# A change to a kernel

A Trainium2 kernel in raw Bass. Each change is traced through the code before it is run; then its result is given, and at the end why.

## The inputs

From the reference program:

~~~python
D_MODEL = 1024
BATCH = 1
SEQ = 512
DEPTH = 2
PLE_DIM = 256
N_EVEN = (DEPTH + 1) // 2
N_ODD = DEPTH // 2
RG_WIDTH = 512
RG_BLOCKS = 8
RG_BLOCK = RG_WIDTH // RG_BLOCKS
RG_CONV = 4
RG_C = 8.0
ML_HEADS = 4
ML_HEAD_DIM = 128
ML_WIDTH = ML_HEADS * ML_HEAD_DIM
ML_CONV = 4
ML_CHUNK = 64
HY_IN = 2 * RG_WIDTH + 4 * ML_WIDTH + 2 * ML_HEADS
HY_MIX = RG_WIDTH + ML_WIDTH
AT_HEADS = 16
AT_KV_HEADS = 4
AT_HEAD_DIM = 64
WINDOW = 128
ROPE_THETA = 10000.0
AT_QKV = (AT_HEADS + 2 * AT_KV_HEADS) * AT_HEAD_DIM
FF_DIM = 3 * D_MODEL
FF_CONV = 3
EPS = 1e-6
N_MIXERS = 4
MACARON_W = 0.5
D_FF = 2816
ROPE_BASE = 10000.0
REL_BUCKETS = 32
REL_MAX_DIST = 128
MLA_HEADS = 16
MLA_Q_RANK = 384
MLA_KV_RANK = 256
MLA_NOPE = 64
MLA_ROPE = 32
MLA_V = 64
MLA_Q_BLOCK = 128
RWKV_HEAD = 64
RWKV_HEADS = D_MODEL // RWKV_HEAD
RWKV_DECAY_LORA = 64
RWKV_A_LORA = 64
RWKV_GATE_LORA = 160
RWKV_GN_EPS = 64e-5
MOBA_HEADS = 16
MOBA_HEAD_DIM = D_MODEL // MOBA_HEADS
MOBA_BLOCK = 256
def setup_inputs(seed=0):
    out = dict(first_inputs(seed))
    for name, value in second_inputs(seed + 1).items():
        if name != "x":
            out[name + "_2"] = value
    return out
def setup_inputs(seed=0):
    import zlib
    import numpy as np
    out = dict(_drawn_inputs(seed))
    spreads = {}
    factors = {'norm_ple': 4.528,
     'rg_b_a': 8.0,
     'rg_b_x': 8.0,
     'ml_conv_b': 6.232,
     'at_q_norm': 8.0,
     'at_k_norm': 8.0,
     'at_sinks': 4.555,
     'ff_conv_b': 3.777,
     'mla_q_norm_2': 8.0,
     'mla_kv_norm_2': 4.984,
     'rwkv_wd1_2': 5.166,
     'rwkv_wd2_2': 4.75,
     'rwkv_a0_2': 4.839,
     'rwkv_gn_w_2': 12.382,
     'rwkv_gn_b_2': 29.003,
     'rwkv_k_k_2': 2.773,
     'rwkv_r_k_2': 3.326}
    for name, (base, spread) in spreads.items():
        noise = np.random.default_rng([zlib.crc32(name.encode()), seed]).standard_normal(out[name].shape)
        drawn = base * np.exp(spread * noise) if base else spread * noise
        out[name] = jnp.asarray(drawn.astype(out[name].dtype))
    for name, factor in factors.items():
        out[name] = (out[name] * factor).astype(out[name].dtype)
    return out
~~~

## The kernel

This version passes the check below. Parts that the changes do not touch are left out, as marked.

~~~python
from contextlib import ExitStack
import numpy as np
import concourse.bass as bass
from concourse import mybir
F32 = mybir.dt.float32
I32 = mybir.dt.int32
ALU = mybir.AluOpType
ACT = mybir.ActivationFunctionType
AX = mybir.AxisListType.X
P = 128
T = 512
NB = T // P
DB = 1024 // P
RING = 3
TILE = 16
# ... lines 16 to 23 left out
def stage(name, products, smalls, blocks):
    STAGES.append((name, products, smalls, blocks))
def first_ffn(n):
    stage(f"norm{n}", 0, 0, 0)
    stage(f"up{n}", 0, 0, 2 * FF1 * DB)
    stage(f"down{n}", 0, 0, DB * FF1)
def second_ffn(n):
    stage(f"norm{n}", 0, 0, 0)
    stage(f"up{n}", 0, 0, 2 * FF2 * DB)
    stage(f"down{n}", 0, 0, DB * FF2)
AHEAD = 3
PLE_BLOCKS = [10 * j + 8 + k for j in range(AHEAD) for k in range(2)] + [10 * j + k for j in range(AHEAD) for k in range(8)] \
    + list(range(10 * AHEAD, 80))
def ple(n):
    stage(f"norm{n}", 0, 0, 0)
    stage(f"ple{n}", 2 * DB - AHEAD + 4, 0, DB * (DB + 2))
stage("norm0", 0, 0, 0)
stage("hy_in", 12 + 2 + 4 + 4 + 4, 8 + 1 + 8 + 4 * 7, 12 * DB + 8 * DB + 8 + 4 * DB)
stage("hy_out", DB + 2, 0, DB * DB)
# ... lines 43 to 49 stand in the diff
ple(5)
second_ffn(6)
stage("norm7", 0, 0, 0)
stage("mla_in", 6, 3, 6 * DB)
stage("mla_q", 16, 16, 3 * 16)
stage("mla_k", 16, 0, 16)
stage("mla_v", 8, 0, 16)
stage("mla", 0, 0, 0)
stage("mla_out", DB + 2, 0, DB * DB)
second_ffn(8)
second_ffn(9)
stage("norm10", 0, 0, 0)
stage("rw_in", 24 + 2 + 16 + 2, 8 + 32 + 8, 24 * DB + 2 * DB + 16 + 2 * DB)
stage("rw", 7 * 16 - 4, 8 * 16 - 4 + 15, 0)
stage("rw_g", 8, 1 + 8, 16)
stage("rw_out", DB + 2, 0, DB * DB)
second_ffn(11)
stage("norm12", 0, 0, 0)
def starts():
    at, m, s, w = {}, 0, 0, 0
    for name, products, smalls, blocks in STAGES:
        at[name] = (m, s, w)
# ... lines 72 to 74 left out
AT = starts()
# ... lines 76 to 81 left out
PARTS_TAKEN = ("P6", "P7", "P5", "P4", "P3")
LAST_PARTS = ("P1", "P2", "P6", "P7", "P4", "P5", "P3")
LAST = DB // 2 - 1
HY_PARTS = {"conv": (0, 96), "gates": (160, 8), "v": (168, 32), "o": (128, 32), "g": (96, 32)}
HY_PRODUCTS = {"conv": 0, "gates": 12, "v": 14, "o": 18, "g": 22}
# ... lines 87 to 92 stand in the diff
    return [(k, min(8, ff - k)) for k in range(0, ff, 8)]
def stream():
    tiles, place, skipped, plain = [], {}, 0, None
    for name, _, _, blocks in STAGES:
# ... lines 97 to 108 left out
        elif name == f"down{n}" and n in DOWNS:
            ff = DOWNS[n]
            for q in range(DB // 2):
                for c, (k, nk) in enumerate(chunks(ff)):
# ... lines 113 to 121 left out
                skipped += FFN_BLOCKS
        else:
            order = range(blocks)
            if name == "hy_in":
# ... lines 126 to 131 stand in the diff
                order = GATE_BLOCKS
            for b in order:
                quarter = b % 8 // 2 if name == "rw_g" and b % 2 else None
                if quarter:
# ... lines 136 to 150 left out
STREAM, PLACE = stream()
TILE_OF = {what: n for n, (what, _) in enumerate(STREAM) if what}
QUARTER_TILES = {what: g for g, what in enumerate(TILE_OF)}
QUARTER_NAMES = list(TILE_OF)
# ... lines 155 to 162 left out
def landings(n):
    return sum(len(pieces(t)) for t in range(n % RING, n + 1, RING))
def plain_tiles(n):
    return sum(what is None for what, _ in STREAM[:n + 1])
def down_parts(n):
    tiles = len(chunks(DOWNS[n]))
    order = []
    for q in range(LAST):
        whole = ("P1", "P2") if q == 0 and n in CONVOLVED else ()
        order += [(tiles * q + c, what) for what in whole for c in range(tiles)]
        order += [(tiles * q + c, what) for c in range(tiles) for what in PARTS if what not in whole]
    if n in CONVOLVED:
        return order + [(tiles * LAST + c, what) for c in range(tiles) for what in LAST_PARTS]
    return order + [(tiles * LAST + c, what) for what in LAST_PARTS for c in range(tiles)]
# ... lines 177 to 180 left out
def sum_buffers():
    place, before, last, turn = {}, {}, {}, 0
# ... lines 183 to 198 left out
def normed_count(n, k, half):
    return DB + 2 * DB * (n - 1) + DB * half + norm_order(n, half).index(k) + 1
# ... lines 201 to 228 left out
        for t, what in down_parts(n):
# ... lines 230 to 259 left out
def constants():
# ... lines 261 to 265 left out
    turn = np.zeros((P, P))
# ... lines 267 to 269 left out
    turn = np.zeros((P, P))
# ... lines 271 to 293 left out
def build(nc, io):
    with ExitStack() as ctx:
        def sb(name, *shape):
            return ctx.enter_context(nc.sbuf_tensor(name, [P, *shape], F32))
        names = {}
        def S(name):
            if name not in names:
                names[name] = ctx.enter_context(nc.semaphore(name))
            return names[name]
        X = sb("residual", DB, T)
        H = sb("normed", DB, T)
        A = sb("area_a", 24, T)
        B = sb("area_b", 24, T)
        ring = sb("weight_ring", RING, TILE * P)
        TM = sb("temporary", 4, T)
        SQ = sb("squares", 2, T)
        RB = sb("rstd", T)
# ... lines 311 to 322 left out
        bank = [ctx.enter_context(nc.psum_tensor(f"bank{b}", [P, T], F32)) for b in range(8)]
        def vec(name, j):
            return V[:, VAT[name] + j, :]
        def const(name, j=0, n=P):
            return C[:, CAT[name] + j * n:CAT[name] + (j + 1) * n]
        product_full, small_full = S("product_full"), S("small_full")
        product_done = [S(f"product_done{b}") for b in range(4)]
        small_done = [S(f"small_done{b}") for b in range(4)]
        def pbank(m):
            return bank[m % 4]
        def sbank(s):
            return bank[4 + s % 4]
        def full(eng, m):
            eng.wait_ge(product_full, m + 1)
        def done(eng, m):
            eng.wait_ge(product_done[m % 4], m // 4 + 1)
        def sfull(eng, s):
            eng.wait_ge(small_full, s + 1)
        def sdone(eng, s):
            eng.wait_ge(small_done[s % 4], s // 4 + 1)
        landed = [S(f"tile_landed{j}") for j in range(RING)]
        tile_used = S("tile_used")
        X_T = io["x"]
        UPDATE = {1: "hy_out", 2: "down1", 3: "ple2", 4: "at_out", 5: "down4", 6: "ple5", 7: "down6",
                  8: "mla_out", 9: "down8", 10: "down9", 11: "rw_out", 12: "down11"}
        def update(n, k):
            return AT[UPDATE[n]][0] + k + (2 if k >= 6 else 0)
        def ple_gate(n, j):
            return AT[f"ple{n}"][0] + (j if j < AHEAD else 2 * j - AHEAD)
# ... lines 352 to 359 stand in the diff
        def part_is_full(eng, name, p, what):
            eng.wait_ge(part_full, PART[name, p, what] + 1)
        def part_is_taken(eng, name, p, what):
            eng.wait_ge(part_taken, TAKEN[name, p, what] + 1)
        def part_is_copied(eng, name, p, what):
            eng.wait_ge(part_copied, COPIED[name, p, what] + 1)
        def tile_landed(eng, n):
            eng.wait_ge(landed[n % RING], 16 * landings(n))
        def tile_weights(n):
            return ring[:, n % RING, :].rearrange("p (b c) -> p b c", c=P)
# ... lines 370 to 372 left out
        HALF = T // 2
# ... lines 374 to 376 left out
        h_halves = H.rearrange("p a (e t) -> p (a e) t", t=HALF)
        half0, half1 = slice(0, HALF), slice(HALF, T)
# ... lines 379 to 395 left out
        def part_bank(what, beside=False):
            return bank[PARTS.index(what)][:, half1 if beside else half0]
        def x_updated(eng, n, k):
# ... lines 399 to 402 left out
            elif name.startswith("ple"):
                eng.wait_ge(S("ple_added"), (DB + 2) * (n // 6) + k + 1 + (2 if k >= 6 else 0))
            else:
                done(eng, update(n, k))
# ... lines 407 to 412 left out
        def half_updated(eng, n, at):
# ... lines 414 to 416 left out
            elif name.startswith("ple"):
                eng.wait_ge(S("ple_added"), (DB + 2) * (n // 6) + 6 + at + 1)
            else:
                done(eng, AT[name][0] + 6 + at)
# ... lines 421 to 427 left out
        def ada_columns(g):
            return bank[7][:, 16:19]
# ... lines 430 to 435 left out
        def hy_in(what, j=0):
            return AT["hy_in"][0] + HY_PRODUCTS[what] + j
        HY_SMALL = {}
        for what, heads in (("rg", range(8)), ("columns", (0,)), ("rows", range(8)), ("scores", (0, 1)), ("sums", (0,)),
                            ("scores", (2,)), ("sums", (1,)), ("square", (0,)), ("scores", (3,)), ("sums", (2,)),
                            ("square", (1,)), ("sums", (3,)), ("square", (2, 3))):
# ... lines 442 to 444 left out
        def hy_small(what, hd=0, part=0):
# ... lines 446 to 455 left out
        def at_columns(what, w):
            o = 16 * ("max", "sum", "sink", "one").index(what) + 4 * (w % 4)
            return SM[:, o:o + 4]
        def at_scores(v):
            return AT["at"][0] + v
        def at_small(what, v):
            return AT["at"][1] + AT_ORDER[what, v]
        def gn_small(what, j):
# ... lines 464 to 472 stand in the diff
        def mla_turned(u):
            return bank[u % 2]
        def mla_output(w):
            return bank[2 + w % 2][:, 0:P]
        def mla_probs(v):
            return (TM if v % 8 < 4 else D)[:, v % 4, 0:(v // 2 % NB + 1) * P]
        def mla_columns(what, w):
            o = 8 * ("max", "sum", "one").index(what) + 2 * (w % 4)
# ... lines 481 to 485 left out
        def rw_in(what, j=0):
# ... lines 487 to 494 left out
        KEY_SUMS, KEY_NORM = bank[4][:, 0:64], D[:, 9, 416:480]
# ... lines 496 to 514 left out
        INVERSE_T = [H[:, 6, :], H[:, 7, :]]
        VALUES_TO_Z = [H[:, 3 * q, :] for q in range(2)]
        TO_Y = [[H[:, 3 * q + 1 + half, :] for half in range(2)] for q in range(2)]
# ... lines 518 to 535 left out
        block = ctx.enter_context(nc.Block())
        @block.sync
        def _(sp):
# ... lines 539 to 576 left out
            for n, (_, _) in enumerate(STREAM):
# ... lines 578 to 593 left out
                if n >= RING:
                    before = STREAM[n - RING][0]
                    if before is None:
                        sp.wait_ge(tile_used, plain_tiles(n - RING))
                    else:
                        part_is_full(sp, *before, "P4")
                for at, k, tile, place, *quarter in pieces(n):
# ... lines 601 to 604 left out
                    sp.dma_start(ring[rows, n % RING, at * P:(at + k) * P], tiles[tile][of, place * P:(place + k) * P])\
                        .then_inc(landed[n % RING], 16)
            for i in range(2 * DB):
                k, half = i % DB, (half0, half1)[i // DB]
                sp.wait_ge(S("result_ready"), i + 1)
                sp.dma_start(io["out"][k * P:(k + 1) * P, half], H[:, k, half]).then_inc(S("result_stored"), 16)
            sp.wait_ge(S("result_stored"), 32 * DB)
        @block.gpsimd
        def _(po):
# ... lines 614 to 620 left out
            for h in range(4):
                for j in range(NB):
                    po.wait_ge(S("ml_exp"), 4 * h + j + 1)
                    w = B[:, 12 + 4 * (h % 2) + j, j * P:(j + 1) * P]
                    po.tensor_tensor(w, w, const("upto"), ALU.mult).then_inc(S("ml_masked"), 1)
# ... lines 626 to 645 left out
            full(po, update(1, DB - 1))
            weight_sums_of(1)
            po.wait_ge(S("ada_summed"), GROUPS)
            po.dma_start(B[:, 2, :].bitcast(I32), io["positions"]).then_inc(S("positions_landed"), 16)
# ... lines 650 to 655 stand in the diff
                for e in range(2):
                    w = at_probs(v)[:, 256 * e + lo:256 * e + 256]
                    i = po.tensor_scalar(w, w, at_columns("one", v // 2)[:, 2 * (v % 2) + e:2 * (v % 2) + e + 1], None, ALU.mult)
                i.then_inc(S("at_probs"), 1)
# ... lines 660 to 671 left out
                po.tensor_scalar(w, w, mla_columns("one", v // 2)[:, v % 2:v % 2 + 1], None, ALU.mult)\
# ... lines 673 to 725 left out
        def _(pe):
            at = {"m": 0, "s": 0, "w": 0, "free_inc": 0, "tiles": []}
            def mm(out, lhsT, rhs, start, stop, inc=None):
                i = pe.matmul(out, lhsT, rhs, start=start, stop=stop)
                if inc is not None:
                    i.then_inc(inc, 1)
                elif at["free_inc"]:
                    i.then_inc(tile_used, at["free_inc"])
                    at["free_inc"] = 0
# ... lines 735 to 743 left out
            def kept(w):
                tile, b = PLACE[w]
                if tile not in at["tiles"]:
                    at["tiles"].append(tile)
                    tile_landed(pe, tile)
                return ring[:, tile % RING, b * P:(b + 1) * P]
            def leave_for(w):
                stay = [t for t in at["tiles"] if t >= PLACE[w][0]]
                at["free_inc"], at["tiles"] = at["free_inc"] + len(at["tiles"]) - len(stay), stay
            def leave_all():
                at["free_inc"], at["tiles"] = at["free_inc"] + len(at["tiles"]), []
            def product():
                m = at["m"]
                at["m"] += 1
                if m >= 4:
                    pe.wait_ge(product_done[m % 4], m // 4)
                return m
# ... lines 761 to 766 left out
            def begin(name):
                assert (at["m"], at["s"], at["w"]) == AT[name], (name, at, AT[name])
            def fill(out, *widths):
                for n in widths:
                    pe.matmul(out[:, 0:n], const("ident"), C[:, CAT["sel"]:CAT["sel"] + n], start=True, stop=True)
            def ple_ahead(n, j):
                pe.wait_ge(S(f"p{n // 3}_landed"), 16)
                part_is_taken(pe, f"down{n - 1}", DB // 2 - 1, ("P7", "P4", "P3")[j])
                at["w"] = AT[f"ple{n}"][2] + 10 * j + 8
                for k in range(2):
                    mm(bank[4 + j][:, :], weight(), PT[:, k, :], k == 0, k == 1, S("ple_projected") if k else None)
            def norm_sum():
                begin("norm0")
                for k, x in ((5, RB[:, :]), (6, SQ[:, 0, :]), (7, SQ[:, 1, :])):
# ... lines 781 to 784 left out
                    for t in range(NB):
                        mm(norm_bank[:, 0:NB], x[:, t * P:(t + 1) * P], const("pick", t, NB), k == 5 and t == 0,
                           k == 7 and t == NB - 1, S("norm_summed") if k == 7 and t == NB - 1 else None)
                pe.wait_ge(S("rstd_ready"), 1)
                for t in range(NB):
                    mm(norm_bank[:, t * P:(t + 1) * P], RSTD[:, t:t + 1].to_broadcast([P, P]), const("ident"), True, True,
                       S("rstd_spread") if t == NB - 1 else None)
            def half_sum(n, half):
                if half == 0:
                    pe.wait_ge(small_done[3], at["s"] // 4)
                    pe.wait_ge(S("half_added"), n)
                    mm(half_bank(n, 0)[:, half0], const("ones"), RB[:, half0], True, False)
                    pe.wait_ge(S("half_squares"), 4 * (n - 1) + 2)
                    slot = x_order(n).index(last_halves(n)[1][0]) % 2
                    mm(half_bank(n, 0)[:, half0], const("ones"), SQ[:, slot, half0], False, True, S("norm_summed"))
                    return
                out = half_bank(n, half)[:, 0:2]
# ... lines 802 to 808 stand in the diff
                    else:
                        pe.wait_ge(S("half_squares"), 4 * (n - 1) + 2 * half + x)
                    for e in range(2):
                        t = 2 * half + e
                        source = RB[:, t * P:(t + 1) * P] if x == 0 else SQ[:, x - 1, t * P:(t + 1) * P]
                        last = x == 2 and e == 1
                        mm(out, source, const("pick", t, NB)[:, 2 * half:2 * half + 2], x == 0 and e == 0, last,
                           S("norm_summed") if last else None)
            def half_spread(n, half):
                pe.wait_ge(S("rstd_ready"), of_norm(n) + half + 1)
                assert half
                for t in (2, 3):
                    mm(half_bank(n, half)[:, t * P:(t + 1) * P], RSTD[:, t:t + 1].to_broadcast([P, P]), const("ident"),
                       True, True, S("rstd_spread") if t % 2 else None)
            def project(rhs, kb, ready, cols=P, rows=P):
                m = product()
                for k in range(kb):
                    ready(k)
                    mm(pbank(m)[0:cols, :], weight()[0:rows, 0:cols], rhs(k)[0:rows, :], k == 0, k == kb - 1,
                       product_full if k == kb - 1 else None)
                return m
            def project_by_input(rhs, ready, outputs=4):
                w0, ms = at["w"], [product() for j in range(outputs)]
                if not PLACE[w0][1]:
                    leave_all()
                for k in range(DB):
                    ready(k)
                    for j in range(outputs):
                        mm(pbank(ms[j])[:, :], kept(w0 + DB * j + k), rhs(k), k == 0, k == DB - 1,
                           product_full if k == DB - 1 else None)
                at["w"] = w0 + DB * outputs
                leave_for(at["w"])
            def project_out(n, rhs):
                w0 = at["w"]
                if not PLACE[w0][1]:
                    leave_all()
                for j, half in last_halves(n):
                    m, cols = product(), (half0, half1)[half]
                    if half:
                        leave_for(w0 + DB * (j - 6))
                    for k in range(DB):
                        if half and j == 6 and k == 4:
                            half_sum(n, 0)
                        mm(pbank(m)[:, cols], kept(w0 + DB * (j - 6) + k), rhs(k)[:, cols], k == 0, k == DB - 1,
                           product_full if k == DB - 1 else None)
                at["w"] = w0 + 2 * DB
            def project_in(n, rhs, first, stride=DB):
                w0, ms = at["w"], [product(), product()]
                if not PLACE[w0][1]:
                    leave_all()
                for half, cols in enumerate((half0, half1)):
                    for j in range(2):
                        for k in range(DB):
                            if half == 0:
                                first(j, k)
                            pe.wait_ge(S("normed_ready"), normed_count(n, k, half)) if j == 0 else None
                            mm(pbank(ms[j])[:, cols], kept(w0 + stride * j + k), rhs(k)[:, cols], k == 0, k == DB - 1,
                               product_full if half and k == DB - 1 else None)
                at["w"] = w0 + stride + DB
            def beside_first(n):
                def between(j, k):
                    if (j, k) == (0, 6):
                        half_sum(n, 1)
                    if (j, k) == (1, 2):
                        half_spread(n, 1)
                return between
            def normed():
                return lambda k: pe.wait_ge(S("normed_ready"), k + 1)
            def settled(k):
                pass
            def token_major(rhs_of, kb, cols, ready):
                ms = []
# ... lines 881 to 917 left out
            def up(n):
# ... lines 919 to 922 left out
                for p, what in up_parts(ff):
# ... lines 924 to 927 left out
                    if p == 0 and what in ("P1", "P2", "P3"):
                        ready = lambda i: pe.wait_ge(S("normed_ready"),
# ... lines 930 to 938 left out
                    elif p == 0 and PARTS.index(what) < 4:
                        b = PARTS.index(what)
                        pe.wait_ge(product_done[b], (at["m"] - b + 3) // 4)
# ... lines 942 to 989 left out
            def ple(n):
# ... lines 991 to 997 left out
                w0 = at["w"]
# ... lines 999 to 1025 left out
            w0 = AT["hy_in"][2]
# ... lines 1027 to 1045 left out
            def gate_columns():
# ... lines 1047 to 1050 left out
                i.then_inc(small_full, 1)
# ... lines 1052 to 1069 left out
            def square_sum(hd):
                s = small()
                pe.wait_ge(S("ml_square"), hd + 1)
                mm(sbank(s)[:, :], const("ones"), SQ[:, hd % 2, :], True, True, small_full)
            at["w"] = w0 + HY_PARTS["v"][0]
            values = [product() for t in range(NB)]
            for k in range(DB):
                w = weight(NB)
                for t in range(NB):
                    mm(pbank(values[t])[:, :], h(k)[:, t * P:(t + 1) * P], w, k == 0, k == DB - 1,
                       product_full if k == DB - 1 else None)
# ... lines 1081 to 1093 left out
            square_sum(0)
# ... lines 1095 to 1097 left out
            square_sum(1)
            filler("o", 3)
            sums(3)
            square_sum(2)
            filler("g", 0)
            filler("g", 1)
            square_sum(3)
# ... lines 1105 to 1115 left out
            ple(2)
            begin("at_in")
            def square_sum(j):
                s = small()
                pe.wait_ge(S("at_square"), j + 1)
                mm(sbank(s)[:, :], const("halves"), SQ[:, j % 2, :], True, True, small_full)
# ... lines 1122 to 1131 stand in the diff
                    square_sum(j - 1)
# ... lines 1133 to 1138 stand in the diff
                    if k == 0:
                        values.append(product())
# ... lines 1141 to 1155 stand in the diff
                    keys = slice((n - 1) * P, (n + 1) * P) if n else slice(0, P)
                    ms = [product(), product()]
# ... lines 1158 to 1165 stand in the diff
                        s = small()
                        pe.wait_ge(S("at_probs"), v + 1)
                        for e in range(2):
                            for b in range(0 if v >= 8 else 1, 2):
                                i = pe.transpose(sbank(s)[:, (2 * e + b) * P:(2 * e + b + 1) * P],
                                                 at_probs(v)[:, (2 * e + b) * P:(2 * e + b + 1) * P], const("ident"))
                        i.then_inc(small_full, 1)
                if w >= LAG + 1:
# ... lines 1174 to 1178 left out
                    for b in range(0 if n else 1, 2):
                        t = n - 1 + b
                        values = A[:, 12 + t // 2, t % 2 * 256 + 64 * g:t % 2 * 256 + 64 * g + 64]
                        for half in range(2):
                            turned = B[:, 12 + (2 * q + half) % 4, :].rearrange("p (e b t) -> p b e t", b=2, t=P)
                            out = sbank(ss[half])[64 * half:64 * half + 64, 0:256].rearrange("p (e t) -> p e t", t=P)
                            mm(out, values, turned[:, b], b == (0 if n else 1), b == 1, small_full if b == 1 else None)
# ... lines 1186 to 1193 left out
            ple(5)
# ... lines 1195 to 1197 left out
            project_in(7, h, beside_first(7))
            for j in range(2, 6):
                project(h, DB, settled)
            for j0, n in ((0, 3), (3, 2)):
                s = small()
                for j in range(n):
                    pe.wait_ge(S("mla_square"), j0 + j + 1)
                    mm(sbank(s)[:, :], const("ones"), SQ[:, (j0 + j) % 2, :], j == 0, j == n - 1,
                       small_full if j == n - 1 else S("mla_square_used"))
            s = small()
            done(pe, AT["mla_in"][0] + 5)
            mm(sbank(s)[:, :], const("turn_mla"), B[:, 21, :], True, True, small_full)
# ... lines 1210 to 1278 left out
            w0 = AT["rw_in"][2]
# ... lines 1280 to 1311 left out
            ms = [product() for j in range(4)]
# ... lines 1313 to 1327 left out
            ms = [product(), product()]
# ... lines 1329 to 1339 left out
            for j in range(8):
                ms = [product(), product()]
# ... lines 1342 to 1389 left out
            def to_z(i):
                c, g = STEPS[i]
                ms = [product(), product()]
# ... lines 1393 to 1397 left out
            def to_y(i):
                c, g = STEPS[i]
                ms = [product(), product()]
# ... lines 1401 to 1415 left out
            def token_keys(i):
# ... lines 1417 to 1422 left out
                t.then_inc(product_full, 1)
# ... lines 1424 to 1476 left out
            def square_sum(i):
                s = small()
                pe.wait_ge(S("gn_square"), i + 1)
                for b in range(2):
                    j = 2 * STEPS[i][1] + b
                    rows = slice(32 * (j % 4), 32 * (j % 4) + 32)
                    mm(sbank(s)[rows, 0:P], const("heads", j // 4, 32), SQY[:, b, :], True, True, small_full if b else None)
# ... lines 1484 to 1513 left out
            w0 = at["w"]
            def gates(h, between):
                ms = []
# ... lines 1517 to 1551 left out
        def _(act):
# ... lines 1553 to 1555 left out
            def own(i):
                count["n"] += 1
                i.then_inc(S("scalar_step"), 1)
                act.wait_ge(S("scalar_step"), count["n"])
            def took(i, m):
                i.then_inc(product_done[m % 4], 1)
# ... lines 1562 to 1583 left out
            def half_root(n, half):
                act.wait_ge(S("norm_summed"), of_norm(n) + half + 1)
                out, sums = (ROOT[:, 2:4], half_bank(n, 1)[:, 0:2]) if half else (RB[:, half0], half_bank(n, 0)[:, half0])
                a(out, sums, ACT.Sqrt, scale=1 / 1024, bias=vec("eps", 0)).then_inc(S("norm_root"), 1)
            def shifted(n, half, first, last):
                if n in MODULATED:
                    cols = (half0, half1)[half]
                    for i in range(first, last):
                        k = norm_order(n, half)[i]
                        act.wait_ge(S("normed_scaled"), 2 * DB * (n - 6) + DB * half + i + 1)
                        a(H[:, k, cols], H[:, k, cols], ACT.Identity, bias=MODS[:, 24 * (n - 6) + k, :])\
                            .then_inc(S("normed_ready"), 1)
# ... lines 1596 to 1616 left out
            def first_norm():
# ... lines 1618 to 1621 left out
                a(ROOT, norm_bank[:, 0:NB], ACT.Sqrt, scale=1 / 1024, bias=vec("eps", 0)).then_inc(S("norm_root"), 1)
# ... lines 1623 to 1665 left out
            def ple(n, between=None):
# ... lines 1667 to 1705 left out
            m0 = AT["hy_in"][0]
# ... lines 1707 to 1756 left out
            def root(hd):
# ... lines 1758 to 1761 left out
                stook(a(TM[:, 1, :], sbank(s)[:, :], ACT.Sqrt, scale=1 / 128, bias=vec("eps", 0)), s)
# ... lines 1763 to 1796 left out
            norm(2, 6)
            def sines():
                act.wait_ge(S("angles"), 1)
                own(a(B[:, 0, :], B[:, 0, :], ACT.Sin))
                own(a(B[:, 1, :], B[:, 1, :], ACT.Sin))
# ... lines 1802 to 1808 stand in the diff
                took(a(TM[:, j % 2, :], pbank(m0 + j)[:, :], ACT.Identity), m0 + j)
                done(act, m0 + j)
                a(SQ[:, j % 2, :], TM[:, j % 2, :], ACT.Square).then_inc(S("at_square"), 1)
                s = at_in_small("sum", j)
                sfull(act, s)
                if j >= 1:
                    act.wait_ge(S("at_scaled"), j)
                stook(a(RB[:, :], sbank(s)[:, :], ACT.Sqrt, scale=1 / 64, bias=vec("eps", 0)), s)
            for w in range(16 + LAG - 1):
# ... lines 1818 to 1820 left out
                for half in range(2):
                    if w < 16:
                        for e in range(2):
                            o = 2 * half + e
                            p = at_probs(2 * w + half)[:, 256 * e + (0 if w >= 4 else 128):256 * e + 256]
                            a(p, p, ACT.Exp, bias=at_columns("max", w)[:, o:o + 1],
                              accum_out=at_columns("sum", w)[:, o:o + 1]).then_inc(S("at_exp"), 1)
# ... lines 1828 to 1839 left out
            ple(5)
# ... lines 1841 to 1854 left out
            m0, s0 = AT["mla_in"][:2]
# ... lines 1856 to 1868 left out
            m0 = AT["mla_q"][0]
# ... lines 1870 to 1872 left out
            m0 = AT["mla_k"][0]
# ... lines 1874 to 1877 left out
            for w in range(8 * NB + MLAG - 1):
                for half in range(2):
                    if w < 8 * NB:
# ... lines 1881 to 1884 left out
                        a(mla_probs(u), mla_scores(u)[:, 0:(n + 1) * P], ACT.Exp, scale=scale,
                          bias=mla_columns("max", w)[:, half:half + 1],
                          accum_out=mla_columns("sum", w)[:, half:half + 1]).then_inc(S("mla_exp"), 1)
# ... lines 1888 to 1984 left out
            def gn_root(cols):
                a(GV[:, cols], GV[:, cols], ACT.Sqrt, scale=1 / 64, bias=vec("gn_eps", 0)).then_inc(S("gn_root"), 1)
# ... lines 1987 to 1989 left out
            for i, (c, g) in enumerate(STEPS):
# ... lines 1991 to 1997 left out
                if i < DB:
                    sdone(act, rw_in_small("bonus", i))
                    a(B[:, 16 + i, :], B[:, 16 + i, :], ACT.Identity, bias=vec("rwkv_gn_b", i)).then_inc(S("gn_shifted"), 1)
# ... lines 2001 to 2026 left out
        def _(dve):
# ... lines 2028 to 2030 left out
            ts, tt, stt = dve.tensor_scalar, dve.tensor_tensor, dve.scalar_tensor_tensor
            def own(i):
                count["n"] += 1
                i.then_inc(S("vector_step"), 1)
                dve.wait_ge(S("vector_step"), count["n"])
            def took(i, m):
                i.then_inc(product_done[m % 4], 1)
            def stook(i, s):
                i.then_inc(small_done[s % 4], 1)
            def first_norm():
# ... lines 2041 to 2043 left out
                for k in range(DB):
                    stt(H[:, k, :], X[:, k, :], vec("norm_mix", k), norm_bank[:, :], ALU.mult, ALU.mult)\
                        .then_inc(S("normed_ready"), 1)
# ... lines 2047 to 2074 left out
            def add_square(n, i):
                if 1 <= i < 6:
# ... lines 2077 to 2079 left out
                    tt(RB[:, :], SQ[:, 0, :] if i == 1 else RB[:, :], SQ[:, i % 2, :], ALU.add).then_inc(S("squares_added"), 1)
            def add_half_square(n):
# ... lines 2082 to 2084 left out
                tt(RB[:, half0], RB[:, half0], SQ[:, slot, half0], ALU.add).then_inc(S("half_added"), 1)
# ... lines 2086 to 2088 left out
            def token_sum(n):
                dve.wait_ge(S("normed_ready"), DB + 2 * DB * n)
# ... lines 2091 to 2113 left out
            def up_gelu(n, layer):
                name, done_taps = f"up{n}", FF1 * layer
                w = lambda tap, j: V[:, j + (VAT["ff_conv_w"] + layer * 3 * FF1 + tap * FF1), :]
                def taps(p):
# ... lines 2118 to 2120 left out
                    stt(GATE[:, 2:], z[:, 0:T - 2], w(0, p), GATE[:, 2:], ALU.mult, ALU.add).then_inc(S("taps_added"), 1)
# ... lines 2122 to 2125 left out
                for p in range(FF1):
# ... lines 2127 to 2130 left out
                    tt(z_of(p)[:, half0], p1, part_bank("P2", p == 1), ALU.add).then_inc(part_taken, 1)
# ... lines 2132 to 2145 left out
                    tt(upper[:, half1], u3, part_bank("P5"), ALU.add).then_inc(part_taken, 1)
                    part_is_full(dve, name, p, "P4")
                    tt(upper[:, half0], u3, part_bank("P4"), ALU.add).then_inc(part_taken, 1)
# ... lines 2149 to 2151 left out
                    tt(z_of(p)[:, half1], u4, part_bank("P3"), ALU.add).then_inc(part_taken, 1)
# ... lines 2153 to 2236 left out
            def add_out(n, sub=None):
                m0 = AT[UPDATE[n]][0]
# ... lines 2239 to 2268 left out
            def ple(n, between={}):
# ... lines 2270 to 2322 left out
            m0 = AT["hy_in"][0]
            def conv(j):
# ... lines 2325 to 2332 left out
                stt(out[:, 3:], raw[:, 0:T - 3], w(0), out[:, 3:], ALU.mult, ALU.add).then_inc(S("conv_done"), 1)
# ... lines 2334 to 2398 left out
            def gated(hd):
# ... lines 2400 to 2402 left out
                own(stt(TM[:, 2, :], A[:, hd, :], vec("ml_norm", hd), TM[:, 1, :], ALU.mult, ALU.mult))
                done(dve, hy_in("o", hd))
                tt(B[:, hd, :], TM[:, 2, :], A[:, 8 + hd, :], ALU.mult).then_inc(S("y_ml"), 1)
            def branch(j):
                dve.wait_ge(S("rg_scanned"), 1)
                done(dve, hy_in("g", j))
# ... lines 2409 to 2434 left out
            def angles():
                dve.wait_ge(S("positions_landed"), 16)
                own(dve.tensor_copy(B[:, 0, :], B[:, 2, :].bitcast(I32)))
                own(ts(B[:, 0, :], B[:, 0, :], vec("inv_freq", 0), None, ALU.mult))
# ... lines 2439 to 2441 left out
                for part in range(3):
                    c = np.float32(rest) if part == 2 else np.float32(np.frexp(rest)[0] * 2 ** 9 // 1 / 2 ** 9 * 2.0 ** np.frexp(rest)[1])
                    rest = rest - float(c)
                    own(stt(B[:, 0, :], B[:, 1, :], -float(c), B[:, 0, :], ALU.mult, ALU.add))
                own(ts(B[:, 0, :], B[:, 0, :], 3.1415925, -3.1415925, ALU.min, ALU.max))
                ts(B[:, 1, :], B[:, 0, :], 0.5, None, ALU.mult).then_inc(S("angles"), 1)
            def cosines():
                dve.wait_ge(S("sines"), 1)
# ... lines 2450 to 2472 stand in the diff
                dve.wait_ge(S("at_exp"), 5 * w + 5)
                own(tt(at_columns("sum", w), at_columns("sum", w), at_columns("sink", w), ALU.add))
                dve.reciprocal(at_columns("one", w), at_columns("sum", w)).then_inc(S("at_one_over"), 1)
            for w in range(16 + LAG + 1):
                if w < 16:
# ... lines 2478 to 2480 left out
                    for half in range(2):
# ... lines 2482 to 2488 left out
                        took(stt(p, scores, 0.125, band, ALU.mult, ALU.add), m)
                        done(dve, m)
# ... lines 2491 to 2514 left out
            own(stt(GS[:, :, 0].rearrange("p (s k) -> p s k", k=8), mods[:, :, 1, :], 1.0, gains, ALU.add, ALU.mult))
            for sub in (0, 2, 3, 5):
                own(ts(mods[:, sub, 2, :], mods[:, sub, 2, :], 0.5, None, ALU.mult))
            ple(5)
# ... lines 2519 to 2527 left out
            def up_silu(n):
# ... lines 2529 to 2537 left out
                for p in range(ff):
# ... lines 2539 to 2541 left out
                    tt(z_of(p)[:, half0], p1, part_bank("P2", p == 1), ALU.add).then_inc(part_taken, 1)
# ... lines 2543 to 2552 left out
                    tt(UPPER[:, half1], u3, part_bank("P5"), ALU.add).then_inc(part_taken, 1)
                    part_is_full(dve, name, p, "P4")
                    tt(UPPER[:, half0], u3, part_bank("P4"), ALU.add).then_inc(part_taken, 1)
                    part_is_full(dve, name, p, "P3")
                    tt(z_of(p)[:, half1], u4, part_bank("P3"), ALU.add).then_inc(part_taken, 1)
# ... lines 2558 to 2577 left out
            m0, s0 = AT["mla_in"][:2]
            for j0, n, name in ((0, 3, "mla_q_norm"), (3, 2, "mla_kv_norm")):
# ... lines 2580 to 2582 left out
                for j in range(n):
                    b = B[:, 16 + j0 + j, :]
                    stt(b, b, vec(name, j), t, ALU.mult, ALU.mult).then_inc(S("mla_normed"), 1)
# ... lines 2586 to 2603 left out
            m0 = AT["mla_v"][0]
# ... lines 2605 to 2610 left out
            for w in range(8 * NB + MLAG + 1):
# ... lines 2612 to 2622 left out
                if 1 <= w <= 8 * NB:
                    dve.wait_ge(S("mla_exp"), 2 * w)
                    dve.reciprocal(mla_columns("one", w - 1), mla_columns("sum", w - 1)).then_inc(S("mla_one_over"), 1)
                if w >= MLAG + 1:
                    q = w - MLAG - 1
                    dve.wait_ge(S("mla_summed"), 2 * q + 2)
                    dve.tensor_copy(H[:, q // NB, q % NB * P:(q % NB + 1) * P], mla_output(q)).then_inc(S("mla_stored"), 1)
# ... lines 2630 to 2640 left out
            def first_mix(k, half):
                b, cols, first = A[:, k, :], (half0, half1)[half], HALF if half else 1
                dve.wait_ge(S("normed_ready"), normed_count(10, k, half))
# ... lines 2644 to 2660 left out
            for j in range(DB):
                done(dve, rw_in("k", j))
                ts(B[:, j, :], A[:, 8 + j, :], vec("rwkv_k_k", j), None, ALU.mult).then_inc(S("kk_raw"), 1)
# ... lines 2664 to 2858 left out
def _gate_up(w, half):
    order = np.arange(2 * half).reshape(2, half // P, P).transpose(1, 0, 2).reshape(-1)
    return _blocks(w[:, order])
def _weights(i):
    hy, at = i["hy_w_in"][0], i["at_w_qkv"][0]
# ... lines 2864 to 2867 left out
        own = np.concatenate([_gate_up(i["ff_w_up"][l], 3072), _blocks(i["ff_w_down"][l])]).reshape(24, 24, P, P)
        return [np.stack([own, ada[24 * l:24 * l + 24]], axis=1).reshape(-1, P, P)]
    def ple(l):
# ... lines 2871 to 2921 left out
    half = np.float32(10000.0) ** (-np.arange(32, dtype=np.float32) * np.float32(2.0 / 64))
# ... lines 2923 to 2965 left out
~~~

## The check

Each version is built for the chip and then run in the instruction-level simulator with its race detector on. The run must end, and the outputs must be finite and agree with the reference within bounds. A version can fail by a data race, a semaphore race, a deadlock, NaN or inf, wrong values, a read of memory that it has not written, or a refusal by the build. The simulator fills memory that was never written with NaN and refuses most reads of bytes that still belong to an earlier tile. The race detector takes semaphore waits and drains, with what follows from them, as order. Queue order serves between TensorE's matmuls and transposes, except in the row-tile case below; on another engine it does not order a compute instruction's write after an earlier compute instruction's read, whatever the distance. It also counts as data races, when nothing orders them, two engines on one PSUM bank and 32-partition quadrant, reads included; two matmuls from different row tiles of one tiling mode into one bank and quadrant; and two Pool instructions in which different Q7 cores both read or both write the same 16 partitions, the cores being counted from each operand's start partition. A wait on an engine's compute instruction covers its earlier compute instructions. Most reads of SBUF or PSUM bytes last written under another tensor's name are refused, padding included.

## Change 1, to the kernel above

~~~diff
--- before.py
+++ after.py
@@ -43,7 +43,7 @@
 first_ffn(1)
 ple(2)
 stage("norm3", 0, 0, 0)
-stage("at_in", 12 + 4, 2 * 12, 12 * DB + 2 * DB)
+stage("at_in", 10 + 4, 2 * 10, 12 * DB + 2 * DB)
 stage("at", 32, 32 * 2, 0)
 stage("at_out", DB + 2, 0, DB * DB)
 first_ffn(4)
@@ -87,6 +87,7 @@
 RW_PARTS = {"k": (64, 64), "w1": (192, 8), "a1": (200, 8), "g": (208, 16), "w2": (224, 8), "a2": (232, 8),
             "v": (128, 64), "r": (0, 64)}
 RW_PRODUCTS = {"k": 0, "w1": 8, "a1": 9, "g": 10, "w2": 12, "a2": 13, "v": 28, "r": 36}
+AT_BLOCKS = list(range(8 * DB, 12 * DB)) + list(range(8 * DB)) + list(range(12 * DB, 14 * DB))
 GATE_BLOCKS = [8 * h + b for h in range(2) for b in (0, 2, 4, 6, 1, 3, 5, 7)]
 LOW_BESIDE = {2: 0, 3: 1, 4: 2, 5: 3}
 def chunks(ff):
@@ -126,6 +127,8 @@
                 order = [b for first, n_blocks in HY_PARTS.values() for b in range(first, first + n_blocks)]
             if name == f"ple{n}":
                 order = PLE_BLOCKS
+            if name == "at_in":
+                order = AT_BLOCKS
             if name == "rw_in":
                 order = [b for first, n_blocks in RW_PARTS.values() for b in range(first, first + n_blocks)]
             if name == "rw_g":
@@ -352,8 +355,10 @@
         def ple_half(n, at):
             return ple_gate(n, 6) + 2 * at
         norm_bank = bank[7]
+        def free_bank(n):
+            return (2, 0, 1, 2)[AT[f"ple{n}"][0] % 4] if n in (2, 5) else 2
         def half_bank(n, half):
-            return bank[7 if half == 0 else 6 if n in (3, 7, 10) else 2]
+            return bank[7 if half == 0 else 6 if n in (3, 7, 10) else free_bank(n)]
         ROOT, RSTD = SM[:, 88:92], SM[:, 92:96]
         part_full, part_taken, part_copied = S("part_full"), S("part_taken"), S("part_copied")
         weight_sums = S("weight_sums")
@@ -464,9 +469,11 @@
             return AT["rw_g"][1] + {"sum": 0, "spread": 1}[what] + j
         def gn_gate(j):
             return AT["rw_g"][0] + j
+        def at_block(j):
+            return 8 + j if j < 2 else j - 2
         def at_in_small(what, b):
             s = AT["at_in"][1]
-            return s + ((2 * b - 1 if b else 0) if what == "sum" else 2 * b + 2 - (b == 11))
+            return s + ((2 * b - 1 if b else 0) if what == "sum" else 2 * b + 2 - (b == 9))
         MLAG = 3
         def mla_scores(u):
             return bank[4 + u % 4]
@@ -650,6 +657,10 @@
             for k in range(DB):
                 x_updated(po, 3, k)
             po.dma_start(PT[:, :, :], io["p"][1]).then_inc(S("p1_landed"), 16)
+            po.wait_ge(S("at_rotated"), 2)
+            for J in range(2):
+                po.dma_start(A[64:P, 10 + J, :], A[0:64, 8 + J, :]).then_inc(S("at_keys_turned"), 16)
+                po.dma_start(A[0:64, 10 + J, :], A[64:P, 8 + J, :]).then_inc(S("at_keys_turned"), 16)
             for v in range(32):
                 lo = 0 if v >= 8 else P
                 po.wait_ge(S("at_one_over"), v // 2 + 1)
@@ -802,7 +813,7 @@
                 if n in (3, 7, 10):
                     pe.wait_ge(small_done[2], (at["s"] + 1) // 4)
                 else:
-                    pe.wait_ge(product_done[2], (at["m"] + 1) // 4)
+                    pe.wait_ge(product_done[free_bank(n)], (at["m"] - free_bank(n) + 3) // 4)
                 for x in range(3):
                     if x == 0:
                         pe.wait_ge(S("squares_added"), 5 * (n + 1))
@@ -1122,10 +1133,27 @@
             def turn(j):
                 s = small()
                 pe.wait_ge(S("at_scaled"), j + 1)
-                mm(sbank(s)[:, :], const("turn"), A[:, j, :], True, True, small_full)
-            project_in(3, h, beside_first(3))
-            leave_for(at["w"])
-            for j in range(1, 12):
+                mm(sbank(s)[:, :], const("turn"), A[:, at_block(j), :], True, True, small_full)
+            w0 = AT["at_in"][2] + 8 * DB
+            def key_weights(j, k):
+                kept(w0 + 2 * DB * j + k)
+                kept(w0 + 2 * DB * j + DB + k)
+                tile, b = PLACE[w0 + 2 * DB * j]
+                assert b == 0
+                return ring[:, tile % RING, :].rearrange("p (e k c) -> p e k c", e=2, c=P)[:, :, k, 0:64]
+            leave_all()
+            ms, between = [product(), product()], beside_first(3)
+            for half, cols in enumerate((half0, half1)):
+                for j in range(2):
+                    for k in range(DB):
+                        if half == 0:
+                            between(j, k)
+                        if j == 0:
+                            pe.wait_ge(S("normed_ready"), normed_count(3, k, half))
+                        mm(pbank(ms[j])[:, cols], key_weights(j, k), H[:, k, cols], k == 0, k == DB - 1,
+                           product_full if half and k == DB - 1 else None)
+            at["w"] = AT["at_in"][2]
+            for j in range(1, 10):
                 if j >= 2:
                     project(h, DB, settled)
                 if j >= 1:
@@ -1133,6 +1161,7 @@
                 if j >= 2:
                     turn(j - 2)
             values = []
+            at["w"] = AT["at_in"][2] + 12 * DB
             for k in range(DB):
                 w = weight(2)
                 for t in range(NB):
@@ -1141,15 +1170,16 @@
                     mm(pbank(values[t])[:, 0:256], h(k)[:, t * P:(t + 1) * P], w, k == 0, k == DB - 1,
                        product_full if k == DB - 1 else None)
                 if k == 0:
-                    square_sum(11)
-                    turn(10)
+                    square_sum(9)
+                    turn(8)
                 if k == DB - 2:
-                    turn(11)
+                    turn(9)
             begin("at")
             s0 = at["s"]
-            pe.wait_ge(S("at_rotated"), 12)
+            pe.wait_ge(S("at_rotated"), 10)
+            pe.wait_ge(S("at_keys_turned"), 64)
             for t in range(NB):
-                done(pe, AT["at_in"][0] + 12 + t)
+                done(pe, AT["at_in"][0] + 10 + t)
             for w in range(16 + LAG + 1):
                 if w < 16:
                     n, g = w // 4, w % 4
@@ -1158,8 +1188,9 @@
                     for e in range(2):
                         for half in range(2):
                             rows = slice(64 * half, 64 * half + 64)
+                            block = (8 if g % 2 == half else 10) + g // 2
                             mm(pbank(ms[half])[:, 256 * e + (0 if n else 128):256 * e + 256],
-                               A[rows, 2 * g + e, n * P:(n + 1) * P], A[rows, 8 + g, keys], True, True,
+                               A[rows, 2 * g + e, n * P:(n + 1) * P], A[rows, block, keys], True, True,
                                product_full if e == 1 else None)
                 if 0 <= w - LAG < 16:
                     for v in (2 * (w - LAG), 2 * (w - LAG) + 1):
@@ -1802,7 +1833,7 @@
                 a(B[:, 1, :], B[:, 1, :], ACT.Square).then_inc(S("sines"), 1)
             ple(2, sines)
             m0 = AT["at_in"][0]
-            for j in range(12):
+            for j in range(10):
                 full(act, m0 + j)
                 if j >= 2:
                     act.wait_ge(S("at_scaled"), j - 1)
@@ -2450,23 +2481,23 @@
                 own(ts(B[:, 1, :], B[:, 1, :], -2.0, 1.0, ALU.mult, ALU.add))
             ple(2, {2: angles, 6: cosines})
             m0 = AT["at_in"][0]
-            for j in range(12 + 1):
-                if j < 12:
+            for j in range(10 + 1):
+                if j < 10:
                     s = at_in_small("sum", j)
                     sdone(dve, s)
                     own(dve.reciprocal(RB[:, :], RB[:, :]))
-                    stt(A[:, j, :], TM[:, j % 2, :], vec("at_q_norm" if j < 8 else "at_k_norm", 0), RB[:, :],
+                    stt(A[:, at_block(j), :], TM[:, j % 2, :], vec("at_k_norm" if j < 2 else "at_q_norm", 0), RB[:, :],
                         ALU.mult, ALU.mult).then_inc(S("at_scaled"), 1)
                 if j >= 1:
-                    b = j - 1
+                    b, x = j - 1, A[:, at_block(j - 1), :]
                     s = at_in_small("turned", b)
                     sfull(dve, s)
                     stook(tt(TM[:, 2 + b % 2, :], sbank(s)[:, :], B[:, 0, :], ALU.mult), s)
-                    own(tt(A[:, b, :], A[:, b, :], B[:, 1, :], ALU.mult))
+                    own(tt(x, x, B[:, 1, :], ALU.mult))
                     sdone(dve, s)
-                    tt(A[:, b, :], A[:, b, :], TM[:, 2 + b % 2, :], ALU.add).then_inc(S("at_rotated"), 1)
+                    tt(x, x, TM[:, 2 + b % 2, :], ALU.add).then_inc(S("at_rotated"), 1)
             for t in range(NB):
-                m = m0 + 12 + t
+                m = m0 + 10 + t
                 full(dve, m)
                 took(dve.tensor_copy(A[:, 12 + t // 2, t % 2 * 256:t % 2 * 256 + 256], pbank(m)[:, 0:256]), m)
             def at_one_over(w):
~~~

### Trace

1. Hunks in order.
 - `stage("at_in", 10 + 4, 2 * 10, ...)`: 14 products instead of 16, 20 smalls instead of 24, still 112 weight blocks.
 - `AT_BLOCKS`: the stream sends blocks 64..95, then 0..63, then 96..111.
 - `free_bank`/`half_bank`: the second-half norm bank for n = 2, 5.
 - `at_block`, and the `b == 9` in `at_in_small`.
 - Pool: four SBUF-to-SBUF DMAs into `A[:, 10..11, :]`, semaphore `at_keys_turned`.
 - `half_sum`: the wait uses `free_bank(n)`.
 - PE `at_in`: packed keys, 64 columns from each of two blocks, then queries; values from block 96.
 - PE `at`: waits of 10 and 64, block choice for the keys.
 - ACT and DVE loops: 12 becomes 10, with `at_block`.

2. Product numbering. hy_in is 0..25, hy_out 26..35, ple2 36..52, and at_in starts at 53. PE takes two key products (53, 54), eight queries (55..62) and four values (63..66). `begin("at")` expects 53 + 14 = 67, which agrees. ACT takes `m0 + j` for j < 10 and DVE takes `m0 + 10 + t`, so each product is released exactly once.

3. Small numbering. PE issues ss0, ss1, t0, ss2, t1, ..., ss8, t7, then ss9, t8, t9. That places ss b at 2b-1 (ss9 = 17), t8 at 18 and t9 at 19. The formula gives 2·9+2-1 = 19 for t9 and 18 for t8. The total is 20. The later shift of smalls is 4, so every later small keeps its bank.

4. Weights. Does `assert b == 0` hold? ple2 has 80 blocks, five whole 16-block tiles, and at_in has 112, seven tiles. If the plain stream opens a new tile after the down tiles, the key tiles are exactly blocks 64..79 and 80..95. The lines that place tiles are left out, so this rests on that assumption. `PLACE` is used by block number elsewhere in the same way (`at["w"] = w0 + HY_PARTS["v"][0]` under a reordered stream).
 Within a tile, `"p (e k c) -> p e k c"` gives e stride 1024 elements and k stride 128; `[:, :, k, 0:64]` is [128, 2, 64], that is 128 columns. The later dims step along one partition, which is all that the Trainium skill's SBUF page lets later dims do. Output [128, 256] and moving [128, 256] match M = 128, N = 256.

5. Ring order. `leave_all()` puts the release on the first key matmul (j = 0, k = 0, `inc` None), before the second key tile's landing is awaited at j = 1. So the reload of that slot is not blocked. After the loop `at["tiles"]` holds two tiles and the old `leave_for` is gone. Then `project` calls `weight()`, whose body is left out. In mla_in, `project_in(7, ...)` runs straight into `project` without `leave_for`, so `weight()` must release a held tile when it moves on; `free_inc` is a count, so several can be released at once. Whether it releases both is not printed. Nothing printed shows a leak.

6. Queries: `at["w"] = AT["at_in"][2]`, then eight projects of eight blocks cover 0..63. Values are then reset to block 96, with eight `weight(2)` calls, ending at 112. The order equals `AT_BLOCKS`.

7. Key product contents. Previously `A[rows, 8 + g, keys]` served both halves, so block 8+g held head g in both column halves; columns 0:64 are head g. Now block 8+J holds head 2J in rows 0..63 and head 2J+1 in rows 64..127. `const("halves")` and `const("turn")` already serve query blocks of two heads, so they work per half. `at_k_norm` was applied to a duplicated head, so its two halves match.

8. Key choice. g = 0, half 0: block 8, rows 0..63, head 0. g = 0, half 1: block 10, rows 64..127, filled from `A[0:64, 8]`, head 0. g = 1, half 0: block 10, rows 0..63, from `A[64:P, 8]`, head 1. g = 3, half 1: block 9, rows 64..127, head 3. All are right.

9. The copies. Pool waits `at_rotated` ≥ 2. DVE's loop increments it at j = 1 (b = 0, block 8) and j = 2 (b = 1, block 9), so both sources are final; DVE later writes only blocks 0..7 and the values at 12, 13. Could an old reader of A 10, 11 be live? The rotation waits on a turn matmul that follows all of down1 on TensorE, and on ACT through `sdone`, so earlier users precede the DMA. PE then waits `at_keys_turned` ≥ 64, the full sum of four DMAs at 16 each, as the DMA page requires. All four share the semaphore, but the only wait is for the grand total. Sources and destinations do not overlap.
 Deadlock? Pool's earlier waits are on norm 3's x and `at_rotated`, neither of which needs Pool's attention loop.

10. Shift of later products by 2. at starts at 67 (was 69), at_out 99, ple5 109, mla_in 126, mla_out 172, rw_in 182, rw 226, rw_out 342. Pairs from two `product()` calls take successive numbers, so they still use two banks.
 ple5: 109 % 4 = 1, gates in banks 1 and 2, `free_bank` = 0. The wait is (109 - 0 + 3)//4 = 28; products 0, 4, ..., 108 number 28. For ple2: start 0, bank 2, (36 - 2 + 3)//4 = 9, products 2..34 number 9. Both counts are exact.

11. Is bank 0 still holding an FFN part at that `half_sum`? Its first matmul waits for `squares_added`, and ACT makes the last of those squares after its copy of down4's last P1, the likely part in bank 0. The second gate product (bank 2) starts only after that sum, since `ple` issues the sum before its gate products. The first gate (bank 1) needs normed half 0. Which part lies in bank 1 is left out (`PARTS`); P1 and P2 are the natural low banks, both read before half 0 is done.

12. Project-out endings. The new final half-products are at_out 107, 108 in banks 3, 0 and mla_out 180, 181 in banks 0, 1; rw_out moves to 2, 3. The passing code ended hy_out in 2, 3 and rw_out in 0, 1, each followed by the same `up`, and its printed waits use `(at["m"] - b + 3) // 4`. So each bank has an order in that path.

13. mla uses fixed banks (`bank[u % 2]`, `bank[2 + w % 2]`). mla_v moves from a start of 166 to 164, mla_out from 174 to 172. The waits that join these banks to the products are left out; mla_out's first four outputs touch all four banks either way, which lessens the dependence on phase.

14. `half_sum(3, 1)` uses bank 6 and `(at["s"] + 1) // 4`, with `at["s"]` at the start of at_in unchanged.

15. Weighing: no printed line shows a fault. The riskiest new access is PE's read of `A[rows, 10 + g // 2, keys]`, closed by `pe.wait_ge(S("at_keys_turned"), 64)`. The remaining doubt is phase-dependent banks in unseen lines (first a bank race in ple5 or mla) and `weight()` with two held tiles (a hang). The forecast is a pass.

Verdict before the run: it passes the check (chance of passing: 75 in 100).

### Result

The version was refused by the build.

~~~text
AssertionError: matmul: the stationary operand (lhsT) lowers to [[6144, 128], [1024, 2], [1, 64]], which must be a [K, M] pattern with exactly one free dimension (got 3 dims including the partition dim); slice or rearrange lhsT so its free dims merge (the compiler back end: "RHS AP can only have one free dimension")
  line 2994, in kernel: build(nc, io)
  line 736, in build: @block.tensor
  line 1153, in _: mm(pbank(ms[j])[:, cols], key_weights(j, k), H[:, k, cols], k == 0, k == DB - 1,
  line 740, in mm: i = pe.matmul(out, lhsT, rhs, start=start, stop=stop)
~~~

## Trying a fix

The build refuses the stationary operand of the key matmul because it lowers to [[6144, 128], [1024, 2], [1, 64]]. The 6144 is the ring row, RING * TILE * P; 1024 is DB * P, the distance between the two heads' blocks; 64 is the columns taken from each. These two free dims cannot merge, since 64 is not 1024. The line `return ring[...].rearrange("p (e k c) -> p e k c", ...)[:, :, k, 0:64]`, added by the change, sets it off; step 4 accepted it by counting 128 columns. A repair must load each head's 64 columns with one free dim and still put head 2J on rows 0..63 and head 2J + 1 on rows 64..127. Two matmuls per k, writing 64 output partitions each, do that without repacking weights in left-out lines.

~~~diff
--- before.py
+++ after.py
@@ -1136,10 +1136,10 @@
                 mm(sbank(s)[:, :], const("turn"), A[:, at_block(j), :], True, True, small_full)
             w0 = AT["at_in"][2] + 8 * DB
-            def key_weights(j, k):
+            def key_weights(j, e, k):
                 kept(w0 + 2 * DB * j + k)
                 kept(w0 + 2 * DB * j + DB + k)
                 tile, b = PLACE[w0 + 2 * DB * j]
                 assert b == 0
-                return ring[:, tile % RING, :].rearrange("p (e k c) -> p e k c", e=2, c=P)[:, :, k, 0:64]
+                return ring[:, tile % RING, (DB * e + k) * P:(DB * e + k) * P + 64]
             leave_all()
             ms, between = [product(), product()], beside_first(3)
@@ -1151,6 +1151,7 @@
                         if j == 0:
                             pe.wait_ge(S("normed_ready"), normed_count(3, k, half))
-                        mm(pbank(ms[j])[:, cols], key_weights(j, k), H[:, k, cols], k == 0, k == DB - 1,
-                           product_full if half and k == DB - 1 else None)
+                        for e in range(2):
+                            mm(pbank(ms[j])[64 * e:64 * e + 64, cols], key_weights(j, e, k), H[:, k, cols], k == 0, k == DB - 1,
+                               product_full if half and e == 1 and k == DB - 1 else None)
             at["w"] = AT["at_in"][2]
             for j in range(1, 10):
~~~

Each stationary operand is now one run of 64 columns. The two outputs lie in different quadrants, so neither start clears the other's bits, and both use all 128 rows, hence one row tile. Only e = 1 signals `product_full`, which covers the earlier e = 0, so the count stays one per product. The attention output already writes 64-partition halves this way. The remaining risk is what the refusal hid: release of two held tiles in `weight()`, and the shifted banks. Chance of passing: 77 in 100.

The patched version passed the check.

The run confirms that single-run weight operands build and that both heads' rows come out right; it also ended without a hang or race, so two held tiles and the shifted banks did not fail. The patch cures the fault for the check, adds no wait and keeps the packed key products. The price is one more matmul for each half, `j` and `k`: 32 key matmuls become 64, each over 256 moving columns. That is as many moving columns as the four key products had before change 1 (32 matmuls of 512), so what the patched version still saves is the two products and the four smalls, with the ACT and DVE work on them. The patched version was not run on a chip.

## Why change 1 failed

The rule comes from the message: a stationary operand must be a [K, M] pattern whose free dims merge into one. Before the change `project_in` passed `kept(w0 + stride * j + k)`, the 128 adjacent columns of one block, so the operand had a single run. The gather from two blocks lost that, at the first key matmul already.

On a chip. The build refuses this version, so no program exists and nothing reaches a chip.

The trace in hindsight. Step 4 went wrong. It derived the pattern exactly, "e stride 1024 elements and k stride 128", and then closed with "that is 128 columns". It used the SBUF page's rule that later dims step along one partition, which concerns which partitions an operand reaches, not how many free dimensions a matmul's stationary operand may have. Step 15 rests on this: its "no printed line shows a fault" is false, since the `return` line of `key_weights` is printed, and its forecast of a pass falls with it.

The printed code gave a hint: stationary operands such as `ring[:, tile % RING, b * P:(b + 1) * P]`, `const("turn")` and `A[rows, 2 * g + e, n * P:(n + 1) * P]` have one free dimension, while the multi-dimensional `turned[:, b]` is a moving operand.

The version of change 1 never ran, so its result did not test the steps on DMAs, key choice and counts. The patched version keeps those lines and passed. Step 5's open question about two held tiles was settled there as far as the check goes: no hang came, with no release added after the key products.

To carry over. When a change slices or rearranges a matmul's `lhsT`, write out its [step, count] list and check that the free dims merge into one; a pattern of several free dims allowed on the moving side is not thereby allowed on the stationary side.
